# A change to a kernel

A Trainium2 kernel in raw Bass. Each change is traced through the code before it is run; then its result is given, and at the end why.

## The inputs

From the reference program:

~~~python
D_MODEL = 1024
BATCH = 1
SEQ = 256
DEPTH = 1
CHUNK = 64
N_ATTN_HEADS = 8
HEAD_DIM = 64
D_ATTN = N_ATTN_HEADS * HEAD_DIM
D_LRU = D_MODEL - D_ATTN
N_LRU_BLOCKS = 8
LRU_BLOCK = D_LRU // N_LRU_BLOCKS
CONV_WIDTH = 4
LRU_C = 8.0
N_IDX_HEADS = 8
IDX_DIM = 64
TOPK_MAX = 256
Q_BLOCK = 128
NUM_BUCKETS = 32
MAX_DISTANCE = 128
D_FF = 2816
N_MOD = 9
EPS = 1e-6
SPLIT_SIZES = (D_ATTN, D_ATTN, D_ATTN, N_IDX_HEADS * IDX_DIM, IDX_DIM, N_IDX_HEADS, D_LRU, D_LRU)
D_IN = sum(SPLIT_SIZES)
DEPTH_2 = 2
HGRN_WIDTH = D_MODEL // 4
HGRN_HEADS = HGRN_WIDTH // HEAD_DIM
HGRN_KEY_DIM = HEAD_DIM
HGRN_VAL_DIM = HEAD_DIM
HGRN_KEY_WIDTH = HGRN_HEADS * HGRN_KEY_DIM
HGRN_CHUNK = 64
ATTN_WIDTH = 3 * D_MODEL // 8
ATTN_HEADS = ATTN_WIDTH // HEAD_DIM
DILATED_PAIRS = ((128, 1), (512, 4), (2048, 16))
ATTN_BLOCK = 128
MAX_DISTANCE_2 = 2048
SSM_WIDTH = D_MODEL - HGRN_WIDTH - ATTN_WIDTH
SSM_HEADS = SSM_WIDTH // HEAD_DIM
SSM_GROUPS = 2
SSM_STATE = 128
SSM_CONV = 4
def setup_inputs(seed=0):
    out = dict(first_inputs(seed))
    for name, value in second_inputs(seed + 1).items():
        if name != "x":
            out[name + "_2"] = value
    return out
def setup_inputs(seed=0):
    import zlib
    import numpy as np
    out = dict(_drawn_inputs(seed))
    spreads = {}
    factors = {'lru_conv_b': 3.131,
     'lru_b_a': 8.0,
     'lru_b_i': 8.0,
     'hgrn_norm_w_2': 8.0,
     'q_norm_w_2': 8.0,
     'k_norm_w_2': 8.0,
     'rel_bias_2': 5.023,
     'ssm_conv_b_2': 3.081,
     'ssm_d_2': 8.0,
     'ssm_norm_w_2': 3.837,
     'ffn_norm_w_2': 8.0,
     'peer_w_query_2': 3.271,
     'peer_sub_keys_2': 3.271,
     'peer_down_2': 3.576,
     'peer_up_2': 3.219}
    for name, (base, spread) in spreads.items():
        noise = np.random.default_rng([zlib.crc32(name.encode()), seed]).standard_normal(out[name].shape)
        drawn = base * np.exp(spread * noise) if base else spread * noise
        out[name] = jnp.asarray(drawn.astype(out[name].dtype))
    for name, factor in factors.items():
        out[name] = (out[name] * factor).astype(out[name].dtype)
    return out
~~~

## The kernel

This version passes the check below. Parts that the changes do not touch are left out, as marked.

~~~python
from contextlib import ExitStack
import math
import numpy as np
import concourse.bass as bass
from concourse import mybir
AF = mybir.ActivationFunctionType
ALU = mybir.AluOpType
AX = mybir.AxisListType
F32 = mybir.dt.float32
F32R = mybir.dt.float32r
U32 = mybir.dt.uint32
T = 256
# ... lines 13 to 26 left out
N_TILES = {"ffn": 3 * NFF, "mix": 33, "hyb": 36, "peer": 264}
FIRST = {}
for _s in STAGES:
    FIRST[_s] = sum(N_TILES[s.rstrip("012")] for s in STAGES[:len(FIRST)])
TILES = sum(N_TILES[s.rstrip("012")] for s in STAGES)
LOWS = {
    "ffn1": ((1, ("dve",)), (3, ("pool",)), (63, ("dve", "dve", "dve", "dve", "dve", "pool")), (66, ("dve",))),
# ... lines 34 to 40 stand in the diff
ADA_AT = {o: n for n, o in enumerate(ADA_ORDER)}
ADA_FIRST = 16
ADA_HALF = 10
ADA_SLOTS = (10, 4)
# ... lines 45 to 49 left out
BESIDE = {
# ... lines 51 to 58 left out
    "peer": (("search", tuple(range(8, 68))), ("gates", tuple(range(70, 134)))),
# ... lines 60 to 76 left out
def beside(stage):
    score = [[] for _ in range(N_TILES[kind_of(stage)])]
    for name, slots in BESIDE[stage if stage in BESIDE else kind_of(stage)]:
        for r in slots:
            score[r].append(name)
# ... lines 82 to 90 left out
def rr(ap):
    return ap.bitcast(F32R)
# ... lines 93 to 97 left out
def half(h):
    return slice(64 * (h % 2), 64 * (h % 2) + 64)
# ... lines 100 to 121 left out
    def tick(self, kind, *key, by=1):
        name = SEMAPHORE.get(kind, kind)
        self.now[name] = n = self.now.get(name, 0) + by
        assert self.value.setdefault((kind, key), n) == n, (kind, key)
        return self.sem(kind), by
# ... lines 127 to 131 left out
class Memory:
    def __init__(self, nc, ctx, cols, consts):
        self.nc, self.cols, self.consts = nc, cols, consts
        ctx.enter_context(nc.sbuf_tensor("arena", [128, COLS], F32))
# ... lines 136 to 138 left out
        self.at, self.end = 0, COLS
        self.raw = [self.get(1024) for _ in range(NRAW)]
        self.hi = [self.get(1024) for _ in range(NSPLIT)]
        self.lo = [self.get(1024) for _ in range(NSPLIT)]
# ... lines 143 to 149 stand in the diff
        self.mod = self.get(72)
        self.lb, self.sp4, self.nw = self.get(12), self.get(4), self.get(4)
        self.scales = self.get3(3, 8)
        self.work_at = self.at
# ... lines 154 to 166 left out
    def get(self, n):
        if self.hole is not None and self.at < self.hole + 2 * D and self.at + n > self.hole:
            self.at = self.hole + 2 * D
        at = self.at
        self.at += -(-n // 8) * 8
        assert self.at <= self.end, (self.at, n)
        return self.tensor(at, n)
    def get3(self, k, n):
        return self.get(k * n).rearrange("p (k n) -> p k n", k=k)
# ... lines 176 to 188 left out
    def const(self, name, con_hyb=None):
        o, n = self.consts[name]
        if o >= self.consts["_first"]:
            return con_hyb[:, o - self.consts["_first"]:o - self.consts["_first"] + n]
        return self.con[:, o:o + n]
class Place:
    pass
def ffn_memory(M, stage):
    m = Place()
    M.begin(M.work_at, COLS - 1024 * (1 + ADA_SLOTS[0 if stage == "ffn1" else 1]))
    m.hid_hi, m.hid_lo = M.get3(NFF, T), M.get3(NFF, T)
    m.row = M.get(1024)
# ... lines 201 to 226 left out
    m.row = M.get(1024)
# ... lines 228 to 246 left out
def hyb_memory(M, stage):
# ... lines 248 to 260 left out
    hi, lo = M.get3(3, T), M.get3(3, T)
# ... lines 262 to 275 left out
def peer_memory(M, stage):
    m = Place()
    m.C = M.tensor(M.work_at, 128 * T).rearrange("p (n t) -> p n t", n=128)
    hole, M.hole = M.hole, None
    M.begin(M.work_at + 128 * T)
    m.keep = M.get3(3, T)
    m.temp = M.get3(2, T)
    m.waiting = [M.get3(8, 32) for _ in range(2)]
    M.hole = hole
# ... lines 285 to 289 left out
    m.chosen = [M.get(2048).bitcast(U32) for _ in range(2)]
    m.place, m.out3 = M.get3(2, 128).bitcast(U32), M.get3(3, 128)
    assert M.at <= M.work_at + 128 * T
    M.hole = None
    M.begin(M.x_at)
    m.o1 = [M.get3(4, 128) for _ in range(2)]
# ... lines 296 to 301 left out
    M.hole = hole
    return m
PLACES = {"ffn": ffn_memory, "mix": mix_memory, "hyb": hyb_memory, "peer": peer_memory}
class Kernel:
    def __init__(self, nc, ctx, dram, tiles, cols, consts):
        self.nc, self.dram, self.tiles = nc, dram, tiles
        self.S = Signals(nc, ctx)
        self.M = Memory(nc, ctx, cols, consts)
        self.place = {s: PLACES[kind_of(s)](self.M, s) for s in STAGES}
        self.banks = [ctx.enter_context(nc.psum_tensor(f"bank{k}", [128, 512], F32))[:, :] for k in range(8)]
        self.bank = {}
class Lane:
    own = None
    def __init__(self, e, K):
        self.e, self.K, self.S, self.M = e, K, K.S, K.M
# ... lines 317 to 320 left out
    def wait_ge(self, kind, *key):
        if self.S.counting:
            return
        name, v = SEMAPHORE.get(kind, kind), self.S.value[kind, key]
        if self.met.get(name, 0) < v:
            self.met[name] = v
            self.e.wait_ge(self.S.sem(kind), v)
# ... lines 328 to 333 left out
    def after_low(self, k):
        self.wait_ge("lo_" + LOW[k], k)
    def hi(self, k):
# ... lines 337 to 358 left out
    def taken(self):
        self.i += 1
        return self.i - 1
    def used(self):
        if self.ahead_first:
            self.ahead()
            self.step()
        else:
            self.step()
            self.ahead()
    def linear(self, n=1):
        for _ in range(n):
            self.taken()
            self.used()
# ... lines 373 to 412 left out
        M, l = self.M, self.name[-1]
# ... lines 414 to 421 left out
        m, M = self.m, self.M
# ... lines 423 to 425 left out
    def gate_counts(self, n):
        return 0 if n < 64 else n - 63 if n < 126 else 64
# ... lines 428 to 453 left out
class Tensor(Lane):
    def __init__(self, e, K):
        super().__init__(e, K)
        self.free = [(b, []) for b in K.banks]
    def take(self):
        bank, freed = self.free.pop(0)
        for event in freed:
            self.wait_ge(*event)
        return bank
    def give(self, bank, *freed):
        self.free.append((bank, freed))
# ... lines 465 to 469 left out
    def weights(self, k):
        return rr(self.M.hi[k % NSPLIT]), rr(self.M.lo[k % NSPLIT])
    def transposes(self, name, src, chunks, ready, freed):
        order, n = in_turn(chunks)
        banks = [self.take() for _ in range(n)]
        for t in range(2):
            for i in order:
                self.wait_ge(*ready(t, chunks[i]))
                o = 256 * (i // n) + 128 * t
                x = self.e.transpose(banks[i % n][:, o:o + 128], src(t, chunks[i]), self.M.const("ident"))
                if t and i + n >= len(chunks):
                    x.then_inc(*self.S.tick("turned", self.s, name, i % n))
        for b in range(n):
            self.K.bank["turned", self.s, name, b] = banks[b]
            self.give(banks[b], freed([c for i, c in enumerate(chunks) if i % n == b][-1]))
    def features(self):
        M = self.M
        shifted = kind_of(self.name) in ("ffn", "mix")
        self.transposes("x", lambda t, k: M.xn[:, t, 128 * k:128 * (k + 1)], list(range(8)),
                        lambda t, k: ("xn", self.s, t, k // 4),
                        lambda k: ("feature", self.s, "x", k) if shifted else ("h_lo", self.s, "x", k))
        if self.s:
            self.ahead()
    def linear_T(self, out):
        M, k = self.M, self.taken()
        hi, lo = self.weights(k)
        self.after_low(k)
        for c in range(8):
            self.wait_ge("h_lo", self.s, "x", c)
            w = slice(128 * c, 128 * (c + 1))
            x = self.mm3(out, (hi[:, w], lo[:, w]), (rr(M.hhi[:, c]), rr(M.hlo[:, c])), c == 0, c == 7)
        x.then_inc(*self.S.tick("tile", k))
        self.used()
        return k
    def pair(self, name, freed, n=2):
        bank = self.take()
        self.K.bank[name] = bank
# ... lines 507 to 512 stand in the diff
        n = 1024 // cols
        for q in range(8 // n):
            k = self.taken()
            hi, lo = self.weights(k)
            self.after_low(k)
            for i in range(n):
                c = n * q + i
                w = slice(cols * i, cols * (i + 1))
                self.wait_ge("h_lo", self.s, "x", c)
                for t in range(2):
                    h = slice(128 * t, 128 * (t + 1))
                    x = self.mm3(banks[t][:, 0:cols], (rr(M.hhi[:, c, h]), rr(M.hlo[:, c, h])), (hi[:, w], lo[:, w]),
                                 c == 0, c == 7)
            x.then_inc(*self.S.tick("tile", k))
            self.used()
        for t in range(2):
            self.give(banks[t], freed[t])
    def contract(self, n, freed, lead=3):
        taken = [self.take() for _ in range(4)]
        banks = self.K.bank["sums", self.s] = [taken[0:2], taken[2:4]]
        def product(t, m, j, part, k):
            hi, lo, event = part
            self.wait_ge(*event)
            self.after_low(k)
            whi, wlo = self.weights(k)
            q, c = slice(128 * t, 128 * (t + 1)), slice(512 * m, 512 * (m + 1))
            return self.mm3(banks[t][m], (hi[:, q], lo[:, q]), (whi[:, c], wlo[:, c]), j == 0, j == n - 1)
        for j in range(n - lead):
            part, k = self.part(j), self.taken()
# ... lines 542 to 545 left out
            self.used()
        tail = [(self.part(n - lead + i), self.taken()) for i in range(lead)]
# ... lines 548 to 559 left out
        for t in range(2):
            for m in range(2):
                self.give(banks[t][m], (freed, self.s, t, m))
    def start(self):
        M, e = self.M, self.e
        self.wait_ge("c_in")
        self.wait_ge("c_ones")
        for m in range(2):
            bank = self.take()
# ... lines 569 to 574 left out
    def rows(self):
        M = self.M
        yield
        bank = self.take()
        self.K.bank["rows", self.s] = bank
        self.wait_ge("gate", self.s)
        self.e.transpose(bank[0:8, 0:128], M.tiny(self.name, "gate", 8), M.const("ident")).then_inc(
# ... lines 582 to 610 left out
    def attention(self, heads, q, k, ready, pause, v, v_ready):
        s, K, M = self.s, self.K, self.M
        groups, parts = score_groups(heads), turn_parts(heads)
        obanks, pending = {}, []
        def scores(g):
            t, lists = groups[g]
            n = 128 * (t + 1)
            banks = [self.take() for _ in lists]
# ... lines 619 to 655 left out
        M, m, e = self.M, self.m, self.e
# ... lines 657 to 673 left out
        bank = self.take()
# ... lines 675 to 706 left out
    def mix(self):
        M, m, e, K = self.M, self.m, self.e, self.K
# ... lines 709 to 714 left out
        bank = self.take()
# ... lines 716 to 723 left out
        for g, (t, lists) in enumerate(score_groups(8)):
# ... lines 725 to 727 left out
            banks = [self.take() for _ in range(2)]
# ... lines 729 to 752 left out
    def levels(self):
        m, e = self.m, self.e
        steps = (0, 1, 2, 4, 8, 16, 32, 64, 128)
        def product(n):
            h = steps[n]
            banks = [self.take() for _ in range(2)]
# ... lines 759 to 785 left out
    def norms(self, i):
        m = self.m
        bank = self.take()
# ... lines 789 to 791 left out
        self.e.matmul(bank, self.M.const("heads", m.con_hyb), flat(m.sq[:, 2 * i:2 * i + 2]), start=True, stop=True).then_inc(
# ... lines 793 to 797 left out
        M, m = self.M, self.m
# ... lines 799 to 832 left out
    def decays(self):
        M, m, e = self.M, self.m, self.e
        bank = self.take()
# ... lines 836 to 844 left out
        for pair in range(3):
# ... lines 846 to 848 left out
            self.wait_ge("decay_w", self.s, pair)
            for i, hh in enumerate((2 * pair, 2 * pair + 1)):
# ... lines 851 to 854 left out
                if i:
                    x.then_inc(*self.S.tick("decay0", self.s, pair))
                x = e.matmul(b1[:, 128 * i:128 * (i + 1)], wi[:, 128:256], ut, start=True, stop=True)
            x.then_inc(*self.S.tick("decay1", self.s, pair))
# ... lines 859 to 863 left out
        bank = self.take()
# ... lines 865 to 881 left out
    def ssm(self):
        M, m, e, s = self.M, self.m, self.e, self.s
# ... lines 884 to 903 left out
        for t in range(2):
# ... lines 905 to 914 left out
            self.give(bank, ("ssm_sum", s, t))
        yield
        yield
    def hyb(self, l):
        M, m, s = self.M, self.m, self.s
# ... lines 920 to 922 left out
        self.pair(("hf", s), [("hyb_sigmoid", s)])
        self.pair(("hq", s), [("hyb_q", s)])
        for i in range(3):
            self.pair(("aqk", s, i), [("qk_square", s, i)])
        self.pair(("dt_in", s), [("dt_copy", s)], 1)
        self.linear_N(("av", s), [("hyb_vh", s, 0, 0), ("hyb_vh", s, 0, 1)])
        self.linear_N(("hg", s), [("hyb_raw", s, 0), ("hyb_raw", s, 1)])
        for i in SSM_PAIRS:
            self.pair(("sx", s, i), [("hyb_xp", s, i)], 1 if i == 2 else 2)
        self.linear_N(("z", s), [("hyb_z", s, 0), ("hyb_z", s, 1)], 256)
        def part(j):
# ... lines 934 to 939 left out
            if name == "attention":
                return rr(m.att_hi[k]), rr(m.att_lo[k]), ("h_lo", s, name, k)
            return rr(M.hhi[:, k]), rr(M.hlo[:, k]), ("h_lo", s, name, k)
        self.part = part
        self.contract(8, "x_new")
    def search(self):
        M, m, e, s = self.M, self.m, self.e, self.s
        for t in range(2):
            for g in range(4):
                bank = self.take()
# ... lines 950 to 957 left out
                yield
                yield
                self.give(bank, ("keys_read", s, t, 2 * g + 1))
            bank = self.take()
# ... lines 962 to 970 stand in the diff
            for j in range(3):
                x = e.transpose(bank[:, 128 * j:128 * (j + 1)], m.out3[:, j], M.const("ident"))
            x.then_inc(*self.S.tick("found_turned", s, t))
            self.give(bank, ("kept", s, t))
            yield
    def gate_product(self, g):
        m = self.m
        bank = self.take()
        self.K.bank["gates", self.s, g] = bank
        self.wait_ge("one_hot1", self.s, g)
        for j in range(4):
            x = self.e.matmul(bank[:, 128 * j:128 * (j + 1)], m.o2[g % 2][:, j], m.o1[g % 2][:, j], start=True, stop=True)
# ... lines 983 to 993 stand in the diff
        for i in range(4):
            self.pair(("pq", s, i), [("peer_q", s, i)])
        self.tasks = {"search": self.search(), "gates": self.gates()}
# ... lines 997 to 1003 stand in the diff
        self.part = lambda j: (rr(m.his[peer_ring(j // 4)][:, j % 4]), rr(m.los[peer_ring(j // 4)][:, j % 4]),
                               ("up_lo", s, j // 4))
        self.contract(128, "x_new")
def peer_ring(n):
    return 0 if n == 0 else 1 + (n - 1) % 2
class Scalar(Lane):
    own = "act_own"
    def hi(self, k):
        M = self.M
# ... lines 1013 to 1015 left out
        self.e.activation(rr(M.hi[k % NSPLIT]), M.raw[k % NRAW], AF.Copy).then_inc(*self.S.tick("hi", k))
    def start(self):
        M = self.M
# ... lines 1019 to 1022 left out
        M, n = self.M, self.n_ada
# ... lines 1024 to 1029 left out
    def squares(self, s, t, halves=(0, 1)):
        M = self.M
        ss = self.norm_of(s, f"x_ss{t}", 2)
        for m in halves:
            c = slice(512 * m, 512 * (m + 1))
# ... lines 1035 to 1041 left out
    def shifted(self, k):
        M, s = self.M, self.s
# ... lines 1044 to 1046 left out
        if k >= 4:
            self.wait_ge("h_lo", s, "x", k - 4)
# ... lines 1049 to 1053 left out
    def plain(self, name, chunks):
        s, hi = self.s, self.split_dest(name)[0]
        n = -(-len(chunks) // 2)
        for i, k in enumerate(chunks):
            self.wait_ge("turned", s, name, i % n)
            if i >= n:
                self.wait_ge("h_lo", s, name, chunks[i - n])
# ... lines 1061 to 1081 left out
    def rows(self):
        yield
        self.wait_ge("gate_turned", self.s)
        self.e.activation(self.m.row[0:8, 0:128], self.K.bank["rows", self.s][0:8, 0:128], AF.Copy).then_inc(
# ... lines 1086 to 1113 left out
        M, e = self.M, self.e
# ... lines 1115 to 1143 left out
    def hidden_part(self, j):
        m, s = self.m, self.s
        self.wait_ge("hidden", s, j)
        self.e.activation(rr(m.hid_hi[:, j]), m.hd[j % 3], AF.Copy).then_inc(*self.S.tick("hidden_hi", s, j))
# ... lines 1148 to 1173 left out
        m, s, M, K = self.m, self.s, self.M, self.K
# ... lines 1175 to 1190 left out
    def recurrence(self):
        M, m, e = self.M, self.m, self.e
# ... lines 1193 to 1216 left out
        e.activation(m.th, m.a2, AF.Ln, bias=M.const("tiny")).then_inc(*self.mark())
# ... lines 1218 to 1229 left out
        e.activation(rs, self.K.bank["lru_norm"][:, 0:256], AF.Ln, scale=1.0 / 512, bias=M.const("eps")).then_inc(
# ... lines 1231 to 1234 left out
        for c in range(4):
            self.wait_ge("lru_scaled", c)
            e.activation(rr(m.rec_hi[:, c]), m.xc[:, c], AF.Copy).then_inc(*self.S.tick("lru_hi", c))
# ... lines 1238 to 1261 left out
    def two(self, dst, event, k, func=AF.Copy, **kw):
        self.linear(2)
        self.wait_ge("tile", self.i - 1)
        self.e.activation(dst, self.K.bank[k].rearrange("p (c t) -> p c t", c=2), func, **kw).then_inc(*self.S.tick(*event))
    def recurrent(self, i):
        M, m, e, bank = self.M, self.m, self.e, self.K.bank["xl", i]
# ... lines 1268 to 1274 left out
    def mix(self):
        M, m, e, K, dram = self.M, self.m, self.e, self.K, self.K.dram
# ... lines 1277 to 1286 left out
        bank = K.bank["ki",]
# ... lines 1288 to 1304 left out
        for i in range(4):
            dst = (m.qT, m.kT)[i // 2]
# ... lines 1307 to 1341 left out
    def norms(self, i):
# ... lines 1343 to 1345 left out
        self.e.activation(rs, self.K.bank["norm", s, i], AF.Ln, scale=1.0 / 64, bias=self.M.const("eps")).then_inc(
# ... lines 1347 to 1372 left out
    def decays(self):
        M, m, e, s = self.M, self.m, self.e, self.s
# ... lines 1375 to 1384 left out
        for pair in range(3):
            b0, b1 = self.K.bank["decay", s, pair]
            h2 = slice(2 * pair, 2 * pair + 2)
            self.wait_ge("decay0", s, pair)
            e.activation(flat(m.eb0[:, h2]), b0, AF.Exp).then_inc(*self.S.tick("decay_exp", s, pair, 0))
            self.wait_ge("decay1", s, pair)
            e.activation(flat(m.eb1[:, h2]), b1[:, 0:256], AF.Exp).then_inc(*self.S.tick("decay_exp", s, pair, 1))
# ... lines 1392 to 1411 left out
        M, m, s, e = self.M, self.m, self.s, self.e
# ... lines 1413 to 1427 left out
    def hyb(self, l):
        M, m, e, K, s, dram = self.M, self.m, self.e, self.K, self.s, self.K.dram
# ... lines 1430 to 1442 left out
        e.activation(flat(m.lf), flat(m.fg), AF.Ln, bias=M.const("tiny")).then_inc(*self.S.tick("hyb_lf", s))
# ... lines 1444 to 1463 left out
        for i in SSM_PAIRS:
            n = 1 if i == 2 else 2
            self.linear(n)
# ... lines 1467 to 1473 left out
        self.linear(2)
# ... lines 1475 to 1486 left out
    def search(self):
        m, s = self.m, self.s
        for t in range(2):
# ... lines 1490 to 1497 left out
            self.e.activation(m.keep[:, :, 128 * t:128 * (t + 1)],
# ... lines 1499 to 1513 left out
        for g in range(61, 64):
            store(g)
    def put(self, n):
        m, s, e = self.m, self.s, self.e
# ... lines 1518 to 1526 stand in the diff
            x = e.activation(dst[:, :, some:], src[:, :, some:], AF.Gelu_apprx_tanh)
        if some > done:
            b = done // 32
            if b >= 2:
                self.wait_ge("block", s, b - 2)
# ... lines 1532 to 1540 stand in the diff
        self.wait_ge("block", s, 7)
        self.wait_ge("gelu_put", s, 126 if n else 124)
        if n in (1, 2):
            self.after_tile(135)
        if n > 2:
            self.after_tile(136 + 4 * (n - 2) + 3)
        self.e.activation(rr(flat(m.his[peer_ring(n)])), flat(m.C[:, 4 * n:4 * n + 4]), AF.Copy).then_inc(
            *self.S.tick("up_hi", s, n))
    def peer(self, l):
        M, m, e, K, s, dram = self.M, self.m, self.e, self.K, self.s, self.K.dram
# ... lines 1551 to 1556 left out
        for n in range(0, 128, 2):
            if n == 62:
                self.ahead_first = False
            self.linear(2)
            self.put(n)
# ... lines 1562 to 1576 left out
class Vector(Lane):
    own = "dve_own"
    def low(self, k):
        M = self.M
        if LOW[k] == "dve":
            self.wait_ge("hi", k)
            self.e.tensor_tensor(rr(M.lo[k % NSPLIT]), M.raw[k % NRAW], M.hi[k % NSPLIT], ALU.subtract).then_inc(
# ... lines 1584 to 1587 left out
        M, n = self.M, self.n_ada
# ... lines 1589 to 1601 left out
        M = self.M
# ... lines 1603 to 1617 left out
        M = self.M
# ... lines 1619 to 1627 left out
    def shifted(self):
        M, s, f = self.M, self.s, self.m.f
        copied = []
        def rest(k):
            self.settle(copied[k])
            self.e.tensor_tensor(rr(M.hlo[:, k]), f[k % 4], M.hhi[:, k], ALU.subtract).then_inc(*self.S.tick("h_lo", s, "x", k))
        for k in range(8):
# ... lines 1635 to 1637 left out
            self.e.tensor_copy(rr(M.hhi[:, k]), f[k % 4]).then_inc(*self.mark())
# ... lines 1639 to 1657 left out
    def plain(self, name, chunks):
        s = self.s
        hi, lo = self.split_dest(name)
        n = -(-len(chunks) // 2)
        for i, k in enumerate(chunks):
            src, column = self.turned_chunk(name, i, n), self.column(name, k)
# ... lines 1664 to 1668 left out
            x.then_inc(*self.S.tick("h_lo", s, name, k))
# ... lines 1670 to 1676 left out
        M, j = self.M, SHIFT[self.name] + 2
# ... lines 1678 to 1685 left out
    def gated_residual(self):
        M, m, s, e = self.M, self.m, self.s, self.e
        def times(t, h):
            self.wait_ge("square", s, "y", t, h)
            self.wait_ge("row_in", s)
            e.tensor_tensor(m.tmp[:, t, h], self.K.bank["sums", s][t][h], m.row[:, 512 * h:512 * (h + 1)], ALU.mult).then_inc(
# ... lines 1692 to 1715 left out
        M, s = self.M, self.s
# ... lines 1717 to 1735 left out
        M, e = self.M, self.e
# ... lines 1737 to 1747 left out
        e.tensor_scalar(M.sp4, l4, 4.0, None, op0=ALU.mult).then_inc(*self.mark())
# ... lines 1749 to 1790 left out
    def hidden_part(self, j):
        m, s = self.m, self.s
        self.wait_ge("hidden_hi", s, j)
        self.e.tensor_tensor(rr(m.hid_lo[:, j]), m.hd[j % 3], m.hid_hi[:, j], ALU.subtract).then_inc(*self.S.tick("hidden_lo", s, j))
# ... lines 1795 to 1819 left out
    def attention(self, heads, bias):
        m, s, M, K, e = self.m, self.s, self.M, self.K, self.e
# ... lines 1822 to 1830 left out
        def attended(t, out):
# ... lines 1832 to 1836 left out
            e.tensor_tensor(out.rearrange("p (h d) -> p h d", h=heads),
                            K.bank["attended", s, t][:, 0:64 * heads].rearrange("p (h d) -> p h d", h=heads),
                            inv.unsqueeze(2).to_broadcast([128, heads, 64]), ALU.mult).then_inc(
                *self.S.tick("attended", s, t))
        return biased, attended
    def select(self):
        M, m, e = self.M, self.m, self.e
# ... lines 1844 to 1854 left out
        for t in range(2):
# ... lines 1856 to 1861 left out
            for h in (0, 3):
                e.tensor_tensor(m.bm[t][:, h:h + 3], m.bias[:, h:h + 3, 256 - n:256],
                                m.score[t].unsqueeze(1).to_broadcast([128, 3, n]), ALU.add).then_inc(*self.mark())
                self.selected = self.n_own
                yield
    def recurrence(self):
        M, m, e = self.M, self.m, self.e
        v8, m8 = M.tiny("mix1", "v8", 4), M.tiny("mix1", "m8", 4)
        self.settle(self.sp4_done)
        e.tensor_scalar(v8, M.sp4, 2.0, None, op0=ALU.mult)
# ... lines 1872 to 1916 left out
        for c in range(4):
            self.wait_ge("lru_hi", c)
            e.tensor_tensor(rr(m.rec_lo[:, c]), m.xc[:, c], m.rec_hi[:, c], ALU.subtract).then_inc(*self.S.tick("lru_lo", c))
        yield
    def mix_attention(self):
        M, m, s, e = self.M, self.m, self.s, self.e
# ... lines 1923 to 1927 left out
        def done(t):
# ... lines 1929 to 1947 left out
    def mix(self):
        M, m, e, K = self.M, self.m, self.e, self.K
# ... lines 1950 to 1957 left out
        for g, (t, lists) in enumerate(score_groups(8)):
# ... lines 1959 to 1961 left out
            for u in range(2):
                self.wait_ge("index_relu", g, u)
                for i, h in enumerate(lists[u]):
                    if h:
                        self.wait_ge(*done)
# ... lines 1967 to 1969 left out
                    done = "index_sum", g, u, i
# ... lines 1971 to 1978 left out
    def levels(self):
        M, m, e, s, K = self.M, self.m, self.e, self.s, self.K
# ... lines 1981 to 1983 left out
        for c in range(2):
            e.tensor_tensor_scan(m.b64[:, c], M.const("reset64", m.con_hyb), m.lf[:, c], 0.0, ALU.mult, ALU.add).then_inc(
                *self.mark())
        for c in range(2):
            e.tensor_tensor_scan(m.b128[:, c], M.const("reset128", m.con_hyb), m.lf[:, c], 0.0, ALU.mult, ALU.add).then_inc(
                *self.mark())
        scanned = self.n_own
        def put(n):
            h = steps[n]
            self.wait_ge("level", s, n)
            for u in range(2):
                bank, A = K.bank["level", s, n][u], m.A[u][:, 0:512]
                if h == 0:
                    x = e.tensor_tensor(A.rearrange("p (g t) -> p g t", g=4), bank.rearrange("p (g t) -> p g t", g=4),
                                        M.const("ident").unsqueeze(1).to_broadcast([128, 4, 128]), ALU.mult)
                else:
                    mask = M.const(f"level{h}", m.con_hyb).bitcast(U32).rearrange("p (n j) -> p n j", j=h)
                    self.wait_ge("level_put", s, n - 1, u)
                    x = e.copy_predicated(A.rearrange("p (g n u j) -> p g n u j", g=4, u=2, j=h)[:, :, :, 1],
                                          mask.unsqueeze(1).to_broadcast([128, 4, 64 // h, h]),
                                          bank[:, 0:256].rearrange("p (g n j) -> p g n j", g=4, j=h))
                x.then_inc(*self.S.tick("level_put", s, n, u))
# ... lines 2006 to 2042 left out
        M, m, s, l = self.M, self.m, self.s, int(self.name[-1])
# ... lines 2044 to 2074 left out
    def decays(self):
        M, m, e, s, l = self.M, self.m, self.e, self.s, self.name[-1]
# ... lines 2077 to 2080 left out
        e.tensor_tensor(d3, self.K.bank["dt", s][:, 0:64].rearrange("p (t h) -> p t h", t=2)[:, :, 0:6],
                        M.col("dt_bias" + l, 0, 6).unsqueeze(1).to_broadcast([128, 2, 6]), ALU.add).then_inc(
# ... lines 2083 to 2093 left out
        for pair in range(3):
# ... lines 2095 to 2101 left out
            x.then_inc(*self.S.tick("decay_w", s, pair))
            yield
        yield
    def hgrn(self):
        M, m, e, s = self.M, self.m, self.e, self.s
# ... lines 2107 to 2110 left out
        e.tensor_reduce(ss, sq, AX.X, ALU.add).then_inc(*self.mark())
# ... lines 2112 to 2119 left out
        M, m, e, s, l = self.M, self.m, self.e, self.s, self.name[-1]
# ... lines 2121 to 2130 left out
    def ssm(self):
        M, m, e, s, K = self.M, self.m, self.e, self.s, self.K
        dtv = M.tiny(self.name, "dtv", 12)
        for g in range(2):
            bank = K.bank["bc", s, g]
            self.wait_ge("bc", s, g)
            e.tensor_tensor(m.bc0[:, g], bank[:, 0:256], M.const("upto_ones"), ALU.mult).then_inc(*self.S.tick("bc_put", s, g, 0))
            e.tensor_tensor(m.bc1[:, g], bank[:, 256:384], M.const("upto"), ALU.mult).then_inc(*self.S.tick("bc_put", s, g, 1))
# ... lines 2139 to 2169 left out
        M, m, s = self.M, self.m, self.s
# ... lines 2171 to 2194 left out
        bank = self.K.bank["keys", s, t, g]
# ... lines 2196 to 2216 left out
    def search(self):
        M, m, e, s = self.M, self.m, self.e, self.s
        e8, r8 = M.tiny(self.name, "e8", 8), M.tiny(self.name, "r8", 8)
        for t in range(2):
# ... lines 2221 to 2228 left out
            e.tensor_tensor(m.cand.rearrange("p (h a b) -> p h a b", h=8, a=16),
                            s4[:, :, 0].unsqueeze(3).to_broadcast([128, 8, 16, 16]),
                            s4[:, :, 1].unsqueeze(2).to_broadcast([128, 8, 16, 16]), ALU.add).then_inc(*self.mark())
# ... lines 2232 to 2265 left out
            for c in range(2):
                self.settle()
                e.tensor_tensor(m.chosen[c].rearrange("p (h k a) -> p h k a", h=8, a=16),
                                t4[:, :, c].unsqueeze(2).to_broadcast([128, 8, 16, 16]),
                                m.place[:, c].rearrange("p (h k) -> p h k", h=8).unsqueeze(3).to_broadcast([128, 8, 16, 16]),
                                ALU.bitwise_xor).then_inc(*self.S.tick("chosen", s, t, c))
                yield
                self.wait_ge("chosen", s, t, c)
                e.tensor_reduce(m.out3[:, 1 + c], m.chosen[c].rearrange("p (k a) -> p k a", a=16), AX.X, ALU.min).then_inc(
# ... lines 2275 to 2279 left out
            e.tensor_tensor(g3, tv3, tv3[:, :, 0:1].to_broadcast([128, 8, 16]), ALU.subtract).then_inc(*self.S.tick("best", s, t))
# ... lines 2281 to 2283 left out
            e.tensor_reduce(e8, g3, AX.X, ALU.add).then_inc(*self.mark())
            self.settle()
            e.reciprocal(r8, e8).then_inc(*self.mark())
            self.settle()
            e.tensor_tensor(g3, g3, r8.unsqueeze(2).to_broadcast([128, 8, 16]), ALU.mult).then_inc(*self.S.tick("found", s, t, 2))
            yield
            yield
# ... lines 2291 to 2297 stand in the diff
            self.wait_ge("x_saved", s)
            if g >= 2:
                self.wait_ge("gates", s, g - 2)
            e.tensor_tensor(o2, iota, m.keep[:, 2, 4 * g:4 * g + 4].unsqueeze(2).to_broadcast(wide), ALU.is_equal).then_inc(
# ... lines 2302 to 2308 stand in the diff
            b = g // 8
            k = 64 + 8 * b
            bank = self.K.bank["gates", s, g].rearrange("p (t n) -> p n t", t=4)
            c = m.C[:, :, 4 * g:4 * g + 4]
            self.wait_ge("gates_copy", s, g)
            self.wait_ge("gelu", s, k - 2)
            e.tensor_tensor(c[:, 0:k], bank[:, 0:k], c[:, 0:k], ALU.mult).then_inc(*self.S.tick("gates_put", s, g))
            if g % 8 == 7:
                n = 126 if b == 7 else k + 8
                c = m.C[:, k:n, 32 * b:32 * b + 32]
                self.wait_ge("gelu", s, n - 2)
                e.tensor_tensor(c, m.waiting[b % 2][:, 0:n - k], c, ALU.mult).then_inc(*self.S.tick("block", s, b))
        for i in range(64):
            if i >= 3:
                store(i - 3)
            one_hots(i)
# ... lines 2325 to 2337 stand in the diff
        self.e.tensor_tensor(rr(flat(m.los[i])), flat(m.C[:, 4 * n:4 * n + 4]), flat(m.his[i]), ALU.subtract).then_inc(
            *self.S.tick("up_lo", s, n))
    def peer(self, l):
        self.features()
        self.linear(8)
        self.tasks = {"search": self.search(), "gates": self.gates()}
# ... lines 2344 to 2351 stand in the diff
                self.up(0)
        self.up(1)
        def part(j):
            if j and j % 4 == 0 and j // 4 + 1 < 32:
# ... lines 2356 to 2359 left out
class Gpsimd(Lane):
    own = "pool_own"
    def low(self, k):
        M = self.M
        if LOW[k] == "pool":
            self.wait_ge("hi", k)
            self.e.tensor_tensor(rr(M.lo[k % NSPLIT]), M.raw[k % NRAW], M.hi[k % NSPLIT], ALU.subtract).then_inc(
                *self.S.tick("lo_pool", k))
    def start(self):
        M, e, dram = self.M, self.e, self.K.dram
# ... lines 2370 to 2373 left out
        M, n = self.M, self.n_ada
# ... lines 2375 to 2381 left out
    def rstd(self, r, v, n, *key):
        half = self.M.const("minus_half")
        self.wait_ge("mean", *key)
        self.e.tensor_tensor(r, v, half if n == 1 else half.to_broadcast([128, n]), ALU.pow).then_inc(*self.S.tick("rstd", *key))
# ... lines 2386 to 2400 left out
        M, s = self.M, self.s
# ... lines 2402 to 2457 left out
        M = self.M
# ... lines 2459 to 2486 left out
        M = self.M
# ... lines 2488 to 2498 left out
        M, m, s = self.M, self.m, self.s
# ... lines 2500 to 2522 left out
    def peer(self, l):
# ... lines 2524 to 2533 left out
class Sync(Lane):
# ... lines 2535 to 2564 left out
    def rows(self):
# ... lines 2566 to 2570 left out
        self.e.dma_start(line, m.row[0:8, 0:128]).then_inc(*self.S.tick("row_out", s, by=16))
        yield
        self.wait_ge("row_out", s)
        self.e.dma_start(m.row, bass.AP(line.tensor, line.offset, [[0, 128], [1, D]])).then_inc(
# ... lines 2575 to 2590 left out
    def peer(self, l):
# ... lines 2592 to 2605 left out
        K = Kernel(nc, ctx, dram, tiles, cols, consts)
# ... lines 2607 to 2665 left out
def constants():
# ... lines 2667 to 2669 left out
    def const(name, v):
        v = np.broadcast_to(np.asarray(v, np.float32), (128, np.shape(v)[1]))
        where[name] = (where["_n"], v.shape[1])
        where["_n"] += v.shape[1]
        parts.append(v)
# ... lines 2675 to 2710 left out
def prepare(inputs):
# ... lines 2712 to 2732 left out
    for l in range(2):
        w = a["w_in_2"][l]
        hq, hf, hi, hg, aq, ak, av, sz, sx, sd = np.split(
# ... lines 2736 to 2750 left out
    def put(name, v):
        cols[name] = cols["_n"]
        cols["_n"] += v.shape[1]
        parts.append(v)
    def column(name, v):
        put(name, v.reshape(-1, 128).T)
    def row(name, v):
# ... lines 2758 to 2795 left out
~~~

## The check

Each version is built for the chip and then run in the instruction-level simulator with its race detector on. The run must end, and the outputs must be finite and agree with the reference within bounds. A version can fail by a data race, a semaphore race, a deadlock, NaN or inf, wrong values, a read of memory that it has not written, or a refusal by the build. The simulator fills memory that was never written with NaN and refuses most reads of bytes that still belong to an earlier tile.

## Change 1, to the kernel above

~~~diff
--- before.py
+++ after.py
@@ -34,7 +34,7 @@
     "mix1": ((33, ("dve",)),),
     "ffn2": ((3, ("dve",)), (63, ("dve", "dve", "dve", "dve", "dve", "pool")), (66, ("dve",))),
     "hyb": ((1, ("dve",)), (3, ("pool",)), (36, ("dve",))),
-    "peer": ((1, ("dve",)), (3, ("pool",)), (11, ("dve", "pool")), (73, ("pool", "pool", "pool", "dve")), (137, ("dve",)),
+    "peer": ((1, ("dve",)), (3, ("pool",)), (11, ("dve", "pool")), (73, ("pool", "pool", "pool", "dve")), (137, ("pool",)),
              (261, ("dve", "pool")), (264, ("dve",))),
 }
 ADA_ORDER = [8 * j + k for k in range(8) for j in (1, 0)] + list(range(16, 72))
@@ -143,7 +143,8 @@
         self.x_at = self.at
         self.x = self.get3(2, D)
         self.fixed_h = self.at
-        self.hhi, self.hlo = self.get3(8, T), self.get3(8, T)
+        self.h = self.get(16 * T).rearrange("p (u c t) -> p u c t", u=2, c=8)
+        self.hhi, self.hlo = self.h[:, 0], self.h[:, 1]
         self.par = self.get(cols["_n"])
         self.con = self.get(consts["_first"])
         self.smalls = [self.get(NSMALL) for _ in range(2)]
@@ -507,6 +508,26 @@
         for i in range(n):
             self.linear_T(bank[:, 256 * i:256 * (i + 1)])
         self.give(bank, *freed)
+    def linear_wide(self, bank):
+        M, e, k = self.M, self.e, self.taken()
+        hi, lo = self.weights(k)
+        self.after_low(k)
+        for c in range(8):
+            self.wait_ge("h_lo", self.s, "x", c)
+            w = slice(128 * c, 128 * (c + 1))
+            e.matmul(bank, hi[:, w], rr(M.h[:, :, c]), start=(c == 0), stop=False)
+            x = e.matmul(bank[:, 0:256], lo[:, w], rr(M.hhi[:, c]), start=False, stop=(c == 7))
+        x.then_inc(*self.S.tick("tile", k))
+        self.used()
+    def down(self, n):
+        s, banks = self.s, []
+        for i in range(2):
+            bank = self.take()
+            self.K.bank["down", s, n + i] = bank
+            banks.append(bank)
+            self.linear_wide(bank)
+        self.give(banks[0], ("gelu_put", s, n) if self.gate_counts(n) >= 8 else ("down_sum", s, n))
+        self.give(banks[1], ("down_sum", s, n + 1))
     def linear_N(self, name, freed, cols=512):
         M, banks = self.M, [self.take() for _ in range(2)]
         self.K.bank[name] = banks
@@ -962,9 +983,9 @@
             self.K.bank["table", s, t] = bank
             e.matmul(bank[:, 0:256], M.const("ident"), M.const("iota")[:, 0:16].unsqueeze(1).to_broadcast([128, 16, 16]),
                      start=True, stop=True).then_inc(*self.S.tick("table", s, t))
-            self.give(bank, ("chosen", s, t, 1))
             for _ in range(17):
                 yield
+            self.give(bank, ("chosen", s, t, 1))
             bank = self.take()
             self.K.bank["found", s, t] = bank
             self.wait_ge("found", s, t, 2)
@@ -983,11 +1004,16 @@
         x.then_inc(*self.S.tick("gates", self.s, g))
         self.give(bank, ("gates_put", self.s, g))
     def gates(self):
+        bank = self.take()
+        self.K.bank["iota", self.s] = bank
+        self.e.matmul(bank[:, 0:128], self.M.const("ident"), self.M.const("iota"), start=True, stop=True).then_inc(
+            *self.S.tick("iota", self.s))
         for g in range(64):
             if g:
                 self.gate_product(g - 1)
             yield
         self.gate_product(63)
+        self.give(bank, ("one_hot1", self.s, 63))
     def peer(self, l):
         M, m, s = self.M, self.m, self.s
         self.features()
@@ -997,7 +1023,7 @@
         for n in range(0, 128, 2):
             if n == 62:
                 self.ahead_first = False
-            self.pair(("down", s, n), [("gelu", s, n)])
+            self.down(n)
             if n == 124:
                 self.ahead_first = True
                 next(self.tasks["gates"], None)
@@ -1518,9 +1544,9 @@
         groups = self.gate_counts(n)
         done = 32 * (groups // 8)
         some = done + 32 if groups % 8 else done
-        src = self.K.bank["down", s, n].rearrange("p (n t) -> p n t", n=2)
+        src, gated = m.temp, self.K.bank["down", s, n].rearrange("p (n t) -> p n t", n=2)
         dst = m.C[:, n:n + 2]
-        self.wait_ge("tile", self.i - 1)
+        self.wait_ge("down_sum", s, n + 1)
         if some < T:
             if n >= 64:
                 self.wait_ge("kept", s, 1)
@@ -1532,9 +1558,7 @@
             k = n - (64 + 8 * b)
             x = e.activation(m.waiting[b % 2][:, k:k + 2], src[:, :, done:some], AF.Gelu_apprx_tanh)
         if done:
-            if n > 72:
-                self.wait_ge("gelu_put", s, n - 2)
-            x = e.activation(m.temp[:, :, 0:done], src[:, :, 0:done], AF.Gelu_apprx_tanh)
+            x = e.activation(gated[:, :, 0:done], src[:, :, 0:done], AF.Gelu_apprx_tanh)
         x.then_inc(*self.S.tick("gelu", s, n))
     def up(self, n):
         m, s = self.m, self.s
@@ -2291,7 +2315,9 @@
             yield
     def gates(self):
         M, m, e, s = self.M, self.m, self.e, self.s
-        iota, wide = M.const("iota").unsqueeze(1).to_broadcast([128, 4, 128]), [128, 4, 128]
+        self.wait_ge("iota", s)
+        row = self.K.bank["iota", s][:, 0:128]
+        iota, wide = row.unsqueeze(1).to_broadcast([128, 4, 128]), [128, 4, 128]
         def one_hots(g):
             o1, o2 = m.o1[g % 2], m.o2[g % 2]
             self.wait_ge("kept", s, 1)
@@ -2302,7 +2328,7 @@
                 *self.S.tick("one_hot2", s, g))
             for j in range(4):
                 t = 4 * g + j
-                x = e.tensor_scalar(o1[:, j], M.const("iota"), m.keep[:, 1, t:t + 1], m.keep[:, 0, t:t + 1], op0=ALU.is_equal,
+                x = e.tensor_scalar(o1[:, j], row, m.keep[:, 1, t:t + 1], m.keep[:, 0, t:t + 1], op0=ALU.is_equal,
                                     op1=ALU.mult)
             x.then_inc(*self.S.tick("one_hot1", s, g))
         def store(g):
@@ -2325,13 +2351,22 @@
             yield
         for g in range(61, 64):
             store(g)
+    def add_halves(self, n):
+        m, s = self.m, self.s
+        if n:
+            self.wait_ge("gelu", s, n - 2)
+        for i in range(2):
+            self.wait_ge("tile", self.i - 2 + i)
+            self.e.tensor_reduce(m.temp[:, i], self.K.bank["down", s, n + i].rearrange("p (u t) -> p t u", u=2), AX.X, ALU.add).then_inc(
+                *self.S.tick("down_sum", s, n + i))
     def put(self, n):
         m, s = self.m, self.s
         done = 32 * (self.gate_counts(n) // 8)
         if done:
             dst = m.C[:, n:n + 2, 0:done]
             self.wait_ge("gelu", s, n)
-            self.e.tensor_tensor(dst, m.temp[:, :, 0:done], dst, ALU.mult).then_inc(*self.S.tick("gelu_put", s, n))
+            src = self.K.bank["down", s, n].rearrange("p (n t) -> p n t", n=2)[:, :, 0:done]
+            self.e.tensor_tensor(dst, src, dst, ALU.mult).then_inc(*self.S.tick("gelu_put", s, n))
     def up(self, n):
         m, s, i = self.m, self.s, peer_ring(n)
         self.wait_ge("up_hi", s, n)
@@ -2344,8 +2379,13 @@
         for n in range(0, 128, 2):
             if n == 62:
                 self.ahead_first = False
-            self.linear(2)
-            self.put(n)
+            self.linear()
+            if n and n <= 124:
+                self.put(n - 2)
+            self.linear()
+            self.add_halves(n)
+            if n >= 124:
+                self.put(n)
             if n == 124:
                 self.ahead_first = True
                 next(self.tasks["gates"], None)
~~~

### Trace

1. Hunks in order.
 - `LOWS["peer"]`: tiles 73 to 136 get their low part from Pool alone.
 - `Memory`: one `self.h` of 16*T columns; `hhi` and `hlo` are its halves.
 - `Tensor.linear_wide` and `down`: a whole bank per tile, keys `("down", s, n+i)`, freed by `down_sum` or `gelu_put`.
 - `Tensor.search`: the `give` of the table bank moves behind 17 yields.
 - `Tensor.gates`: one bank, `iota`, held for the whole task.
 - `Tensor.peer`: calls `down`.
 - `Scalar.put`: source is `m.temp`, gated output goes to the down bank, waits changed.
 - `Vector.gates`: iota is read from PSUM.
 - `Vector.add_halves`, `put` and `peer`: sum of halves into `m.temp`, `put` one pair later.

2. Low parts. `after_low(k)` waits on `"lo_" + LOW[k]`, and both `low` methods test `LOW[k]`, so producer and waiter move together. The Pool one still waits `hi` and ticks `lo_pool`. SBUF to SBUF subtraction is legal on Pool. Closed.

3. Memory. Two `get3(8, T)` took 2048 + 2048 columns, both multiples of 8; `get(4096)` takes the same. `u=2, c=8` puts `h[:, 0]` on the first 2048 columns. Layout and total are unchanged.

4. `linear_wide`. `M.h[:, :, c]` is [128, 2, 256], 512 moving elements with strides 2048 and 1; output is 512 fp32, exactly one bank. The unchanged table matmul also pairs a flat output with a 3-D moving operand, so the shapes need only agree in count. At c=0 the first matmul has `start=True` and covers all 512 columns; the second adds lo·hhi into 0:256. Halves are hi·hhi + lo·hhi and hi·hlo, all three products. Is a missing `stop` on columns 256:512 harmful? The Trainium skill's PSUM page says `last_mm` behaves as 0x0 and has no observable effect, so the data are complete. `tile` sits on the last matmul, and matmuls complete in program order (the Trainium skill's TensorE page). Each tile has its own bank, so `start` clears nobody else's bits.

5. `add_halves`. After both `linear()` calls `self.i - 2 + i` names tiles of n and n+1. The view "p (u t) -> p t u" reduced on X gives 256 fp32 sums into `m.temp[:, i]`: one PSUM input, SBUF output, legal. Who still reads temp? Scalar's gelu of n-2; `wait_ge("gelu", s, n - 2)` covers it, since the tick is on Scalar's last activation of that pair.

6. Temp is now written from n=0, formerly from n=72. It is allocated with `M.hole = None`, so it may overlay the region skipped by others. The definition of the hole is left out. The first write follows tile 9, which follows the PE transposes of `xn` and all `h_lo`, so an overlay on `xn` is ordered. `keep`, `temp` and `waiting` are disjoint from C and from one another; the scratch assert keeps the search buffers below `work_at + 128*T`. No printed line shows another live user.

7. `Scalar.put`. It waits `down_sum` n+1, issued on the Vector queue after n, so both halves of temp are ready and both banks have been read. Then for done > 0 it writes `gated` in bank n, fp32, legal. Does anything else hold that bank? PE gives it with `gelu_put` n exactly when `gate_counts(n) >= 8`: n=70 counts 7, n=72 counts 9, giving done=32. The conditions match. The removed wait `gelu_put` n-2 protected temp as output; that output is now a bank, whose previous user was awaited by PE at `take`. Vector's `put` waits `gelu` n, reads one PSUM and one SBUF operand, then ticks `gelu_put`. No two engines meet in the bank.

8. Put coverage. n=2..124 puts 0..122; n=124 also puts 124; n=126 puts 126. Each once, ascending, so counter values keep their order. Scalar's `up(0)` awaits `gelu_put` 124, which Vector issues before the n=126 pair.

9. Banks in the gates phase: 8 less iota is 7. Per pair PE takes D0, G(r-1), D1, G(r) with r = n-62, and gives G, G, D0, D1. The queue at the start of a pair is the last seven gives: G(r-4), D0(n-4), D1(n-4), G(r-3), G(r-2), D0(n-2), D1(n-2). So:
 - D0 needs `gates_put` r-4.
 - G(r-1) needs `gelu_put` n-4, issued by Vector in pair n-2.
 - D1 needs `down_sum` n-3, from pair n-4.
 - G(r) needs `gates_put` r-3, issued by Vector in its first step of the present pair, before `add_halves(n)` waits for any tile.
 Middle trip n=80, r=18: G(18) needs `gates_put` 15, the step i=18 store, and its block wait is `gelu` 78, whose sums Vector made in the preceding pair. No cycle.

10. Vector's new tile wait against stores. Store(8b) falls in pair 64+8b and wants `gelu` 62+8b; block b falls in pair 72+8b and wants `gelu` 70+8b. Both belong to the preceding pair. The last stores 61..63 run after `put(124)` and want `gelu` 124 and gate 63; PE issues gate 63 right after `down(124)`, taking a bank freed by `gates_put` 60, done at step 63. Closed.

11. Search phase. Pairs take D0 and D1 from eight banks, and some also a K, held over three steps. PE waits for `found` at step 29, the second slot of pair n=28, so Vector may run steps up to 30 before it needs a later tile. The Vector and Scalar yields are partly left out. The table bank could have come up too early under the doubled demand, but its give now stands after 17 yields, next to the wait for `found`, which lies behind `chosen`.

12. Iota. Identity times 0..127 is exact in fp32. PE writes it at the first gates step; Vector waits `iota` first. `tensor_tensor` has PSUM iota and SBUF keep, one PSUM tensor input; in `tensor_scalar` the pointers do not count. The bank is given with `one_hot1` 63, after the last read, before `contract` takes four.

13. Weighing: races on temp and on the down bank close by `gelu` n-2, `down_sum` n+1 and `gelu_put`. The bank rotation has a consistent order. Left over are unseen task yields in the search, the hole, and any strictness about `stop`. The riskiest access is Scalar's write into the down bank, closed by `self.give(banks[0], ("gelu_put", s, n) ...)`. The forecast is that the version passes.

Verdict before the run: it passes the check (chance of passing: 76 in 100).

### Result

The version passed the check.

## Why change 1 passed

A near version deadlocked:

~~~text
DeadlockException: Deadlock detected!
simulate(): machine quiescent with 26 timeline(s) still parked — deadlock:
  core 0 I-17336: parked on SemWait { wait: SyncWait { sync_type: semaphore, id: 193, ant_name: Some("chosen"), wait_mode: sem_ge_imm, wait_value: Some(2), wait_reg: None }, receive_overhead_ns: 12 }
  core 0 I-2227: parked on SemWait { wait: SyncWait { sync_type: semaphore, id: 125, ant_name: Some("hi"), wait_mode: sem_ge_imm, wait_value: Some(233), wait_reg: None }, receive_overhead_ns: 35 }
[cut]
~~~

From that version to this one:

~~~diff
--- before.py
+++ after.py
@@ -984,7 +984,7 @@
             e.matmul(bank[:, 0:256], M.const("ident"), M.const("iota")[:, 0:16].unsqueeze(1).to_broadcast([128, 16, 16]),
                      start=True, stop=True).then_inc(*self.S.tick("table", s, t))
-            self.give(bank, ("chosen", s, t, 1))
             for _ in range(17):
                 yield
+            self.give(bank, ("chosen", s, t, 1))
             bank = self.take()
             self.K.bank["found", s, t] = bank
@@ -2381,7 +2381,10 @@
                 self.ahead_first = False
             self.linear()
+            if n and n <= 124:
+                self.put(n - 2)
             self.linear()
             self.add_halves(n)
-            self.put(n)
+            if n >= 124:
+                self.put(n)
             if n == 124:
                 self.ahead_first = True
~~~

`linear_wide` fills a whole bank per tile, so each pair takes two banks where it took one, and the bank queue turns faster. The weak spot is the table bank.

The near version gave it at its take. With three search yields per key group, one of them among the left-out lines, twelve steps precede the table, so it is taken in the pair n=12. Six later takes (D1 of n=12, then both banks of n=14 and n=16, and the first of n=18) use up the others. The seventh, for tile n=19, draws the table bank. PE then waits `("chosen", s, t, 1)`, which is value 2 for t=0, before issuing that tile.

Vector issues in order. It would reach the second `chosen` only after `add_halves(18)`, whose wait on the tile of n=19 needs that bank. The message shows a wait on `chosen` with value 2, likely PE's. Vector's exact step is among left-out lines, and the wait on `hi` 233 is likely downstream.

Here `self.give(bank, ("chosen", s, t, 1))` stands after `for _ in range(17): yield`. The bank stays out of the queue until PE is about to wait for `found`, which Vector issues after `chosen`. The rule is from the code: `take` is first in, first out and waits for the freeing event in PE's program order. The message does not implicate the move of `put`.

The trace in hindsight. The forecast was right. Step 11 decided it: it named the table bank, the doubled demand and the `give` behind 17 yields, though it did not count the take at which an early give would bite (the bank for n=19). False: step 6, "The first write follows tile 9". The loop in `add_halves` waits for tile 8 (`self.i - 2 + i` with i=0) and writes `m.temp[:, 0]` before it waits for tile 9; the ordering after `h_lo` still holds. The bank rotation of step 9 and the store pairs of step 10 recount correctly. Steps 6 and 11 rested partly on left-out lines, the hole and the task yields. The pass settles those and the `stop` doubt for the simulator only; a chip was not run.

To carry over. When a change makes a loop take more banks from a first-in, first-out pool, recount for each bank given early which later take draws it, and check that its freeing event does not lie behind work that needs that take.
